# A change to a kernel

A Trainium2 kernel in raw Bass. Each change is traced through the code before it is run; then its result is given, and at the end why.

## The inputs

From the reference program:

~~~python
D_MODEL = 1024
BATCH = 1
SEQ = 256
DEPTH = 1
MLSTM_HEADS = 4
MLSTM_HEAD_DIM = D_MODEL // 8
MLSTM_WIDTH = MLSTM_HEADS * MLSTM_HEAD_DIM
HGRN_HEADS = 4
HGRN_HEAD_DIM = D_MODEL // 8
HGRN_WIDTH = HGRN_HEADS * HGRN_HEAD_DIM
MIX_WIDTH = MLSTM_WIDTH + HGRN_WIDTH
CONV_WIDTH = 4
MLSTM_CHUNK = 64
HGRN_CHUNK = 16
D_FF = ((8 * D_MODEL // 3 + 255) // 256) * 256
FFN_RESIDUAL_WEIGHT = 0.5
EPS = 1e-6
N_MOD = 9
M_NEG = -1e30
PROJ_SPLITS = [MLSTM_WIDTH, MLSTM_WIDTH, MLSTM_WIDTH, MLSTM_WIDTH, 2 * MLSTM_HEADS,
               HGRN_WIDTH, HGRN_WIDTH, HGRN_WIDTH, HGRN_WIDTH]
PROJ_WIDTH = sum(PROJ_SPLITS)
PROJ_IDX = list(np.cumsum(PROJ_SPLITS)[:-1])
CHUNK = 64
Q_BLOCK = 128
FOX_HEADS = 8
FOX_HEAD_DIM = 64
FOX_WIDTH = FOX_HEADS * FOX_HEAD_DIM
RWKV_HEADS = 8
RWKV_HEAD_DIM = 64
RWKV_WIDTH = RWKV_HEADS * RWKV_HEAD_DIM
W_LORA = 64
A_LORA = 64
G_LORA = 128
GN_EPS = 64e-5
PEER_HEADS = 8
PEER_N_KEYS = 128
PEER_N_EXPERTS = PEER_N_KEYS * PEER_N_KEYS
def setup_inputs(seed=0):
    out = dict(first_inputs(seed))
    for name, value in second_inputs(seed + 1).items():
        if name != "x":
            out[name + "_2"] = value
    return out
def setup_inputs(seed=0):
    import zlib
    import numpy as np
    out = dict(_drawn_inputs(seed))
    spreads = {}
    factors = {'ffn1_pre_g': 3.673,
     'ffn1_post_g': 4.79,
     'mix_post_g': 2.893,
     'mlstm_conv_b': 8.0,
     'mlstm_norm_g': 3.788,
     'hgrn_norm_g': 3.726,
     'ffn2_pre_g': 4.123,
     'ffn2_post_g': 5.045,
     'fox_f_bias_2': 35.128,
     'rwkv_w2_2': 8.0,
     'rwkv_k_k_2': 44.794,
     'rwkv_k_a_2': 4.348,
     'rwkv_ln_g_2': 5.377,
     'rwkv_ln_b_2': 45.225,
     'ln1_b_2': 3.945,
     'ln2_b_2': 5.685}
    for name, (base, spread) in spreads.items():
        noise = np.random.default_rng([zlib.crc32(name.encode()), seed]).standard_normal(out[name].shape)
        drawn = base * np.exp(spread * noise) if base else spread * noise
        out[name] = __import__('jax').numpy.asarray(drawn.astype(out[name].dtype))
    for name, factor in factors.items():
        out[name] = (out[name] * factor).astype(out[name].dtype)
    return out
~~~

## The kernel

This version passes the check below. Parts that the changes do not touch are left out, as marked.

~~~python
from contextlib import ExitStack
import concourse.bass as bass
import numpy as np
from concourse import mybir
ALU = mybir.AluOpType
ACT = mybir.ActivationFunctionType
F32 = mybir.dt.float32
F32R = mybir.dt.float32r
FP16 = mybir.dt.float16
U32 = mybir.dt.uint32
AX_X = mybir.AxisListType.X
P = 128
S, D, F = 256, 1024, 2816
TT, KT, FT = S // P, D // P, F // P
# ... lines 15 to 26 left out
WEIGHT_UNIT = 2.0 ** 15
# ... lines 28 to 31 left out
SLOTS, CHUNK = 4, 2048
# ... lines 33 to 89 left out
        self.banks, self.done, self.free = banks, done, free
        self.filled, self.emptied = Count(), Count()
    def take(self, pe):
        c = self.filled
        pe.wait_ge(self.free, c.at(c.n + 1))
        c.n += 1
        return self.banks[(c.n - 1) % 4]
# ... lines 97 to 102 left out
    def get(self, eng):
        c = self.emptied
        eng.wait_ge(self.done, c.at(c.n + 1))
        c.n += 1
        return self.banks[(c.n - 1) % 4]
# ... lines 108 to 126 left out
def program(nc, dram, out, where):
    ctx = ExitStack()
    with ctx:
        sems = {}
        stream = dram["stream"]
        def sem(name):
            if name not in sems:
                sems[name] = ctx.enter_context(nc.semaphore(name))
            return sems[name]
# ... lines 136 to 144 left out
        ring_flat, yT_flat, yb, field, tiny = [sb(name, [P, n]) for name, n in shared.items()]
# ... lines 146 to 149 left out
        yb = yb[:, :].rearrange("p (t d) -> p t d", t=TT)
        ring = ring_flat[:, :].rearrange("p (g n) -> p g n", g=SLOTS)
        ring_r = ring_flat_r[:, :].rearrange("p (g n) -> p g n", g=SLOTS)
        yT = yT_flat[:, :].rearrange("p (k s) -> p k s", s=S)
        y_rest, y_top = [x[:, :].rearrange("p (t k s) -> p t k s", t=TT, s=P) for x in (yT_r, yb_r)]
# ... lines 155 to 167 left out
        A = Banks(banks[:4], sem("act_bank_filled"), sem("act_bank_free"))
        V = Banks(banks[4:], sem("dve_bank_filled"), sem("dve_bank_free"))
# ... lines 170 to 192 left out
        def own_chunk(tag):
            (place, place_r, at), tops = own_at[tag]
            return place[:, at:at + CHUNK], place_r[:, at:at + CHUNK], tops
# ... lines 196 to 203 left out
        ident = cst("ident")
        ones_32 = tiny[:, KT * 32:KT * 32 + 32]
        turned_at = {}
        landed = [sem(f"chunk_landed{j}") for j in range(SLOTS)]
        begun = sem("chunk_begun")
        chunks = Count()
# ... lines 210 to 216 left out
        def a(ins):
            a_steps.n += 1
            ins.then_inc(sem("act_step"), 1)
            nc.scalar.wait_ge(sem("act_step"), a_steps.at(a_steps.n))
        def next_chunk(pe):
            g = chunks.n
            n = 16 * (g // SLOTS + 1)
            pe.wait_ge(landed[g % SLOTS], n if chunks.term is None else chunks.term * (16 // SLOTS) + n)
# ... lines 225 to 237 left out
        def top_chunk_act(act, gap=0):
            g = top_chunks.n
            n = 16 * (g // SLOTS + 1)
            act.wait_ge(landed[g % SLOTS], n if top_chunks.term is None else top_chunks.term * (16 // SLOTS) + n)
            act.wait_ge(begun, top_chunks.at(g - gap))
            top_chunks.n += 1
            weight_splits["act"].n += 1
            for half, top in enumerate(slot_of("act")):
                nc.scalar.copy(top, ring[:, g % SLOTS, half * HALF:(half + 1) * HALF]).then_inc(sem("weight_top_ready"), 1)
        def rest_chunk_dve(dve, parts=range(2)):
            c = weight_splits["dve"]
            if 0 in parts:
                rest_chunks.n += 1
                c.n += 1
            g = rest_chunks.n - 1
            for i in parts:
                top = slot_of("dve")[i]
                half = slice(i * HALF, (i + 1) * HALF)
                done = 2 * c.n - 1 + i
                dve.wait_ge(sem("weight_top_ready"), done if c.term is None else c.term * 2 + done)
                ins = nc.vector.tensor_tensor(ring_r[:, g % SLOTS, half], ring[:, g % SLOTS, half],
                                              top.bitcast(F32), ALU.subtract)
            if 1 in parts:
                ins.then_inc(weights_split, 1)
            return ins
        def next_split_chunk(pe, k_tiles):
            g, c = chunks.n, weight_splits["pe"]
            c.n += 1
            pe.wait_ge(weights_split, c.at(c.n))
            chunks.n += 1
            rest = ring_r[:, g % SLOTS, :].rearrange("p (k n) -> p k n", k=k_tiles)
            tops = [x.rearrange("p (k n) -> p k n", k=k_tiles // 2) for x in slot_of("pe")]
            return [(tops[k // (k_tiles // 2)][:, k % (k_tiles // 2), :], rest[:, k, :]) for k in range(k_tiles)]
        def own_top_act(act, tag):
            whole, _, tops = own_chunk(tag)
# ... lines 273 to 275 left out
        def own_rest_pool(pool, tag):
            whole, rest, tops = own_chunk(tag)
            for i, top in enumerate(tops):
                half = slice(i * HALF, (i + 1) * HALF)
                pool.wait_ge(sem(f"own_top_{tag}"), i + 1)
                nc.gpsimd.tensor_tensor(rest[:, half], whole[:, half], top.bitcast(F32), ALU.subtract
                                        ).then_inc(sem(f"own_split_{tag}"), 1)
# ... lines 283 to 285 left out
        def three_passes(pe, bank, stays, moves, start, stop):
            (s_top, s_rest), (m_top, m_rest) = stays, moves
            first = pe.matmul(bank, s_top, m_top, start=start, stop=False)
            pe.matmul(bank, s_top, m_rest, start=False, stop=False)
            return first, pe.matmul(bank, s_rest, m_top, start=False, stop=stop)
# ... lines 291 to 294 left out
        def rstd_dve(dst, ss, n, scale, eps, meanwhile=None):
            roots["dve"] += 1
            nc.vector.tensor_scalar(small[:, 0:n], ss, scale, eps, ALU.mult, ALU.add).then_inc(root_asked, 1)
# ... lines 298 to 306 left out
        def bank_root_act(act, end, t, need):
# ... lines 308 to 314 left out
            nc.scalar.activation(small[:, 388 + t:389 + t], small[:, 385 + 2 * t:386 + 2 * t], ACT.Sqrt, bias=small[:, 380 + t:381 + t],
                                 scale=1.0 / D).then_inc(sem("bank_root"), 1)
        def norm_root_act(act, t, ready, value):
            act.wait_ge(ready, value)
            a(nc.scalar.activation(act_junk, xh[:, t, :], ACT.Square, accum_out=small[:, 394 + t:395 + t]))
            nc.scalar.activation(small[:, 396 + t:397 + t], small[:, 394 + t:395 + t], ACT.Sqrt, bias=eps_col,
                                 scale=1.0 / D).then_inc(sem("norm_root"), 1)
# ... lines 322 to 332 left out
        def normed_dve(t, sh, tag):
            rstd = inverse_root_dve(t)
            for n in range(2):
                at = slice(n * 512, (n + 1) * 512)
                nc.vector.scalar_tensor_tensor(yb[:, t, at], yb[:, t, at], rstd, mod[:, sh, at], ALU.mult, ALU.add
                                               ).then_inc(sem(f"y_{tag}"), 1)
# ... lines 339 to 368 left out
        def layer_norm_act(act, order):
            for t, n in order:
# ... lines 371 to 377 left out
                else:
# ... lines 379 to 385 left out
                    nc.scalar.activation(small[:, 396 + t:397 + t], small[:, 394 + t:395 + t], ACT.Sqrt,
                                         bias=ln_eps_col, scale=1.0 / D).then_inc(sem("norm_root"), 1)
# ... lines 388 to 394 left out
        def centred_dve(dve, t, gain):
            means["dve"] += 1
            dve.wait_ge(sem("mean_known"), means["dve"])
            nc.vector.scalar_tensor_tensor(yb[:, t, :], xh[:, t, :], small[:, 406 + t:407 + t], gain, ALU.add, ALU.mult)
        def layer_out_dve(t, shift, tag):
            rstd = inverse_root_dve(t)
            for n in range(2):
                at = slice(n * 512, (n + 1) * 512)
                nc.vector.scalar_tensor_tensor(xh[:, t, at], yb[:, t, at], rstd, shift[:, at], ALU.mult, ALU.add
                                               ).then_inc(sem(f"y_{tag}"), 1)
# ... lines 405 to 411 left out
            nc.vector.memset(small[:, 509:510], 0.0).then_inc(V.free, 2)
        def busy_pe(pe, queue, n):
            c = queue.filled
            pe.wait_ge(queue.free, c.at(c.n + 1))
# ... lines 416 to 422 stand in the diff
            for t in range(TT):
                busy_pe(pe, A, WAITED[tag][t])
                for k in range(0, KT, 4):
                    pe.wait_ge(sem(ready or f"y_{tag}"), 2 * t + k // 4 + 1 if tag in IN_HALVES else t + 1)
                    bank = A.take(pe)
                    for j in range(4):
                        ins = pe.transpose(bank[:, j * P:(j + 1) * P], src[:, t, (k + j) * P:(k + j + 1) * P],
                                           ident)
                    ins.then_inc(A.done, 1)
            if WAITED[tag][2]:
                busy_pe(pe, V, WAITED[tag][2])
        def turn_split_act(act, tokens=range(TT)):
            for t in tokens:
                for k in range(0, KT, 4):
                    bank = A.get(act)
                    nc.scalar.copy(y_top[:, t, k:k + 4, :], bank[:, :].rearrange("p (j s) -> p j s", j=4)
                                   ).then_inc(sem("y_top_ready"), 1)
        turns = Count()
        def turn_split_dve(dve, first_bank, parts=range(2 * TT)):
            for i in parts:
# ... lines 443 to 446 left out
                nc.vector.tensor_tensor(y_rest[:, t, k:k + 4, :], bank[:, :].rearrange("p (j s) -> p j s", j=4),
                                        y_top[:, t, k:k + 4, :].bitcast(F32), ALU.subtract).then_inc(A.free, 1)
        def moving_pe(pe, queue, k_tiles=KT, src=None):
            src = yT if src is None else src
            two = [queue.take(pe), queue.take(pe)]
            for c in range(0, k_tiles, 4):
                w = next_chunk(pe)[:, :].rearrange("p (k n) -> p k n", k=4)
                for t in range(TT):
                    for k in range(4):
                        ins = pe.matmul(two[t][:, :], src[:, c + k, t * P:(t + 1) * P], w[:, k, :],
                                        start=(c + k == 0), stop=(c + k == k_tiles - 1))
                        if t == 0 and k == 0:
                            ins.then_inc(begun, 1)
                    if c + k == k_tiles - 1:
                        ins.then_inc(queue.done, 1)
        def staying_pe(pe, queue, src=None):
            src = yT if src is None else src
            bank = queue.take(pe)
            w = next_chunk(pe)[:, :].rearrange("p (k n) -> p k n", k=KT)
            for j in range(2):
                for k in range(KT):
                    ins = pe.matmul(bank[:, j * S:(j + 1) * S], w[:, k, j * P:(j + 1) * P], src[:, k, :],
                                    start=(k == 0), stop=(k == KT - 1))
                    if j == 0 and k == 0:
                        ins.then_inc(begun, 1)
            ins.then_inc(queue.done, 1)
        def moving_split_pe(pe, queue):
            two = [queue.take(pe), queue.take(pe)]
            for c in range(0, KT, 4):
                w = next_split_chunk(pe, 4)
                for t in range(TT):
                    for k in range(4):
                        first, last = three_passes(pe, two[t][:, :], (y_top[:, t, c + k, :], y_rest[:, t, c + k, :]), w[k],
                                                   c + k == 0, c + k == KT - 1)
                        if t == 0 and k == 0:
                            first.then_inc(begun, 1)
                    if c + k == KT - 1:
                        last.then_inc(queue.done, 1)
        def staying_split_pe(pe, queue):
            bank = queue.take(pe)
            w = next_split_chunk(pe, KT)
            for j in range(2):
                for k in range(KT):
                    first, last = three_passes(pe, bank[:, j * S:(j + 1) * S].rearrange("p (t s) -> p t s", t=TT),
                                               [x[:, j * P:(j + 1) * P] for x in w[k]],
                                               (y_top[:, :, k, :], y_rest[:, :, k, :]), k == 0, k == KT - 1)
# ... lines 493 to 498 stand in the diff
            rest = rest.rearrange("p (k n) -> p k n", k=KT)
            tops = [x.rearrange("p (k n) -> p k n", k=KT // 2) for x in tops]
            pe.wait_ge(sem(f"own_split_{tag}"), 2)
            pe.wait_ge(A.free, turned - 1)
            bank = queue.take(pe)
            for j in range(2):
                for k in range(KT):
                    if j == 0 and k == KT // 2:
                        pe.wait_ge(A.free, turned)
                    at = slice(j * P, (j + 1) * P)
                    _, last = three_passes(pe, bank[:, j * S:(j + 1) * S].rearrange("p (t s) -> p t s", t=TT),
                                           (tops[k // 4][:, k % 4, at], rest[:, k, at]),
                                           (y_top[:, :, k, :], y_rest[:, :, k, :]), k == 0, k == KT - 1)
            last.then_inc(queue.done, 1)
        def output_pe(pe, stage, tag):
            chunk_at[stage] = chunks.n
            split_stage("pe", stage)
            four = [V.take(pe) for _ in range(4)]
            def part(w, n, t, c):
                for k in range(4):
                    first, last = three_passes(pe, four[2 * t + n][:, :], (y_top[:, t, c + k, :], y_rest[:, t, c + k, :]), w[k],
# ... lines 520 to 523 left out
            for c in (0, 4):
                w = next_split_chunk(pe, 4)
                for t in range(TT):
                    pe.wait_ge(A.free, turned_at[tag] + 4 + 2 * t + c // 4 + 1)
                    first, last = part(w, 0, t, c)
                    if t == 0:
                        first.then_inc(begun, 1)
# ... lines 531 to 533 left out
            for t in range(TT):
                for c in (0, 4):
                    first, last = part(w[c // 4], 1, t, c)
                    if t == c // 4:
                        first.then_inc(begun, 1)
                    if c:
                        last.then_inc(V.done, 1)
        V_seen, V_end, chunk_at = {}, {}, {"ffn1": 2 * 4}
        silu_c = tiny[:, 0:KT * 32].rearrange("p (k n) -> p k n", k=KT)
        ADA, ADA_FIRST = N_MOD * D // 512, 4
        FIRST_ROWS = [2, 3, 0, 1]
        HOSTED = [4, 5, 6, 7, 8, 9]
        LOOPED = {0: 12, 2: 13, 4: 14, 5: 15}
        BEHIND = {"ffn1": (10, 11), "mix": (16, 17)}
# ... lines 548 to 552 left out
        def first_rows_pe(pe, bank, tile, c):
# ... lines 554 to 556 left out
            for k in range(4):
                ins = pe.matmul(bank[32 * k:32 * k + 32, :], silu_c[:, 4 * c + k, :], w[:, k, :],
                                start=(c == 0 and k > 0), stop=(c == 1))
                if k == 0:
                    ins.then_inc(begun, 1)
            if c == 1:
                ins.then_inc(A.done, 1)
        def first_sum_pe(pe, bank, tile, queue=A):
# ... lines 565 to 571 left out
        def ada_groups_pe(pe, tile, halves=(0, 1)):
            if 0 in halves:
                ada_groups_pe.bank = A.take(pe)
            bank = ada_groups_pe.bank
            for c in halves:
                w = next_chunk(pe)[:, :].rearrange("p (k n) -> p k n", k=4)
                for k in range(4):
                    ins = pe.matmul(bank[32 * k:32 * k + 32, :], silu_c[:, 4 * c + k, :], w[:, k, :],
                                    start=(c == 0), stop=(c == 1 and k > 0))
                    if k == 0:
                        ins.then_inc(begun, 1)
            if 1 not in halves:
                return
            pe.matmul(bank[0:32, :], ones_32, arena1[:, tile * 512:(tile + 1) * 512], start=False, stop=True
                      ).then_inc(A.done, 1)
        def ada_sum_pe(pe, tile, but=0):
# ... lines 588 to 646 left out
        def ada_dve(dve):
# ... lines 648 to 660 left out
            for n in range(2):
# ... lines 662 to 668 left out
                if n == 1:
                    split_stage("dve", "ffn")
                    rest_chunks.n = chunk_at["ffn1"]
                    rest_chunk_dve(dve, (0,)).then_inc(sem("first_half_split"), 1)
# ... lines 673 to 677 left out
        def first_turn_dve(dve, i):
# ... lines 679 to 682 left out
            nc.vector.tensor_tensor(y_rest[:, t, k:k + 4, :], bank[:, :].rearrange("p (j s) -> p j s", j=4),
                                    y_top[:, t, k:k + 4, :].bitcast(F32), ALU.subtract).then_inc(V.free, 1)
# ... lines 685 to 690 left out
        def ada_behind_sums_act(act, where):
            for tile in BEHIND[where]:
                ada_sum_act(act, tile)
            mark(f"rows_behind_{where}", A.free, 4 + A.emptied.n)
# ... lines 695 to 737 left out
        def first_tile_pe(pe, queue):
            turned = V.filled.n + 4
            rest = ring_r[:, chunks.n % SLOTS, :].rearrange("p (k n) -> p k n", k=KT)
            tops = [x.rearrange("p (k n) -> p k n", k=KT // 2) for x in top_slot("ffn", 0)]
            bank = queue.take(pe)
            for half in range(2):
# ... lines 744 to 749 left out
                for j in range(2):
                    at = slice(j * P, (j + 1) * P)
                    for k in range(half * 4, half * 4 + 4):
# ... lines 753 to 755 left out
                        if j == k == 0:
                            first.then_inc(begun, 1)
            last.then_inc(queue.done, 1)
        def ffn_pe(pe, tag):
# ... lines 760 to 796 left out
            for g in range(FT // 2 - 2):
                w = next_split_chunk(pe, 2)
                for t in range(TT):
# ... lines 800 to 802 left out
                    if t == 0:
                        first.then_inc(begun, 1)
# ... lines 805 to 807 left out
            for t in range(TT):
                for i in range(2):
                    first = down_part(last_two[i], FT // 2 - 2 + i, t)
                    if t == i:
                        first.then_inc(begun, 1)
# ... lines 813 to 827 left out
        def ffn_act(act, tag):
# ... lines 829 to 831 left out
            filled = Count()
            filled.n = V_seen[tag]
            def gate(g, j):
# ... lines 835 to 839 left out
                act.wait_ge(V.done, filled.at(filled.n))
# ... lines 841 to 880 left out
        mix2_rows = 2 * ADA + FT + FT // 2 + 6 + 10 + 4 + FT + FT // 2
# ... lines 882 to 939 left out
        v_m = arena3[:, 0:1024].rearrange("p (t w) -> p t w", t=TT)
# ... lines 941 to 959 left out
        t_ax, t_e, t_l, t_lf, t_b, t_x, t_nm, t_m, t_den, t_em, t_rec = [
# ... lines 961 to 970 left out
        def narrow_pe(pe, n):
            bank = V.take(pe)
            for t in range(TT):
                both = bank[:, 2 * t * n:2 * (t + 1) * n].rearrange("p (x n) -> p x n", x=2)
                for k in range(KT):
                    at = slice(k * n, (k + 1) * n)
                    pe.matmul(both, y_top[:, t, k, :], narrow_parts[:, :, at], start=(k == 0), stop=False)
                    last = pe.matmul(both[:, 0, :], y_rest[:, t, k, :], narrow_top[:, at], start=False, stop=(k == KT - 1))
# ... lines 979 to 981 left out
        def cumulate_pe(pe, ready, lf, n):
            pe.wait_ge(sem(ready), 1)
# ... lines 984 to 987 left out
        def rows_pe(pe, ready, x, heads):
            pe.wait_ge(sem(ready), 1)
            for h in range(0, heads, 2):
                bank = V.take(pe)
                for j in range(2):
                    for t in range(TT):
                        ins = pe.transpose(bank[:, j * S + t * P:j * S + (t + 1) * P],
                                           x[:, t, h + j:h + j + 1].broadcast_to([P, P]), ident)
                ins.then_inc(V.done, 1)
# ... lines 997 to 1017 stand in the diff
                bank = A.take(pe)
                for h in range(HEADS):
                    ins = pe.transpose(bank[:, h * P:(h + 1) * P], hk_tok[:, t, h * P:(h + 1) * P], ident)
                ins.then_inc(A.done, 1)
            values_w = []
            def values_piece(i):
                t, n = divmod(i, 2)
                bank = V.take(pe)
                if i == 0:
                    values_w.extend(next_split_chunk(pe, 4))
                for k in range(KT):
                    if i == 0 and k == 4:
                        values_w.extend(next_split_chunk(pe, 4))
                    first, last = three_passes(pe, bank[:, 0:S], (y_top[:, t, k, :], y_rest[:, t, k, :]),
                                               [x[:, n * S:(n + 1) * S] for x in values_w[k]], k == 0, k == KT - 1)
                    if (i, k) in ((0, 0), (3, 4)):
                        first.then_inc(begun, 1)
# ... lines 1035 to 1091 left out
            def read_out(i):
# ... lines 1093 to 1097 left out
                read_at[i] = V.filled.n
# ... lines 1099 to 1104 left out
            for i in range(HEADS * TT):
# ... lines 1106 to 1110 left out
                if i in LOOPED:
                    ada_groups_pe(pe, LOOPED[i])
# ... lines 1113 to 1117 left out
            turn_pe(pe, yb, "mixed")
            output_pe(pe, "w_out", "mixed")
            V_end["mix"] = V.filled.n
            ada_groups_pe(pe, BEHIND["mix"][0])
        def mix_act(act):
# ... lines 1123 to 1128 stand in the diff
                nc.scalar.copy(conv_in[:, 2 * c:2 * c + 2, PAD:], bank[:, :].rearrange("p (j s) -> p j s", j=2)
# ... lines 1130 to 1140 stand in the diff
                                     ACT.Silu).then_inc(A.free, 1)
                top_chunk_act(act)
            top_chunk_act(act)
            for t in range(TT):
                bank = A.get(act)
                nc.scalar.activation(f_tok[:, t, :], bank[:, :], ACT.Sigmoid).then_inc(A.free, 1)
# ... lines 1147 to 1153 stand in the diff
                nc.scalar.activation(mixg[:, t, 0:W1], bank[:, :], ACT.Sigmoid).then_inc(A.free, 1)
            top_chunk_act(act)
            def conv_silu(h):
                act.wait_ge(sem("conv_done"), 5 + h)
                for c in (h, HEADS + h):
                    ins = nc.scalar.activation(qk_ch[:, c, :], qk_ch[:, c, :], ACT.Silu, bias=col("conv_b")[:, c:c + 1])
# ... lines 1160 to 1162 left out
            top_chunk_act(act)
            act.wait_ge(sem("conv_done"), 8)
            top_chunk_act(act, 1)
# ... lines 1166 to 1176 left out
            for h in range(HEADS):
                nc.scalar.activation(dm[:, h, 0:P], dm[:, h, 0:P], ACT.Exp, bias=t_nm[:, 0, h:h + 1])
                nc.scalar.activation(dm[:, h, P:3 * P], dm[:, h, P:3 * P], ACT.Exp, bias=t_nm[:, 1, h:h + 1]
                                     ).then_inc(sem("m_weights"), 1)
            nc.scalar.activation(t_em, t_nm, ACT.Exp).then_inc(sem("m_weights"), 1)
# ... lines 1182 to 1189 left out
            def decay_exp(i):
                e = decayed[i % 2][:, 0].rearrange("p l s -> p (l s)")
                for a0, b0 in ((0, 512), (512, NL * P)) + (((NL * P, NL * P + 2 * P),) if i % TT else ()):
                    bank = A.get(act)
                    nc.scalar.activation(e[:, a0:b0], bank[:, 0:b0 - a0], ACT.Exp).then_inc(A.free, 1)
# ... lines 1195 to 1243 left out
            act.wait_ge(begun, chunk_at["w_out"] + 2)
# ... lines 1245 to 1251 left out
            tops_behind_own_act("ffn", "ffn2")
        def mix_pool(pool):
            pool.wait_ge(sem("masks_in"), 16)
            pool.wait_ge(begun, chunk_at["mix"] + 2)
# ... lines 1256 to 1262 left out
            for t in range(TT):
                y, gain = [x[:, t, 0:W1].rearrange("p (h w) -> p h w", w=P) for x in (yb, mixg)]
# ... lines 1265 to 1271 left out
            for t in range(TT):
                y = yb[:, t, W1:W1 + heads * P].rearrange("p (h w) -> p h w", w=P)
                rstd = head_rstd[:, 8:8 + TT * heads].rearrange("p (h t) -> p t h", t=TT)[:, t, :]
                nc.gpsimd.tensor_tensor(y, y, rstd.unsqueeze(2).broadcast_to([P, heads, P]), ALU.mult).then_inc(sem("h_scaled"), 1)
        def mix_dve(dve):
# ... lines 1277 to 1284 stand in the diff
            vec.scalar_tensor_tensor(t_ax, gate8[:, :, HEADS:], -1.0, gate8[:, :, HEADS:], ALU.mult, ALU.max).then_inc(sem("m_gates"), 1)
            rest_chunk_dve(dve)
            dve.wait_ge(sem("norms_in"), 16)
            dve.wait_ge(sem("masks_in"), 16)
            vec.tensor_tensor(lb, norms[:, D:D + W1], norms[:, D + W1:D + 2 * W1], ALU.subtract
                              ).then_inc(sem("lb_diff"), 1)
# ... lines 1291 to 1296 stand in the diff
                w = lambda j: col("conv_w")[:, j * 8 + c:j * 8 + c + 1]
                v(vec.tensor_scalar(qk_ch[:, c, :], conv_in[:, c, 0:S], w(0), None, ALU.mult))
                for j in (1, 2):
                    v(vec.scalar_tensor_tensor(qk_ch[:, c, :], conv_in[:, c, j:j + S], w(j), qk_ch[:, c, :],
                                               ALU.mult, ALU.add))
                vec.scalar_tensor_tensor(qk_ch[:, c, :], conv_in[:, c, 3:3 + S], w(3), qk_ch[:, c, :],
                                         ALU.mult, ALU.add).then_inc(sem("conv_done"), 1)
                if c % 2:
                    rest_chunk_dve(dve)
            for _ in range(2):
                rest_chunk_dve(dve)
# ... lines 1308 to 1311 left out
            rest_chunk_dve(dve)
            dve.wait_ge(sem("lb_ready"), 1)
            v(vec.tensor_scalar(one_lb, lb, -1.0, 1.0, ALU.mult, ALU.add))
            await_mark(dve, "forget")
            wide = lambda r: r.unsqueeze(1).broadcast_to([P, TT, W1])
            v(vec.tensor_tensor(f_tok, f_tok, wide(one_lb), ALU.mult))
# ... lines 1318 to 1327 stand in the diff
                    x, b, d = bank[:, j * S:(j + 1) * S], t_b[:, :, h + j], dm[:, h + j, :]
                    vec.scalar_tensor_tensor(d[:, 0:P], x[:, 0:P], b[:, 0:1], cst("causal"), ALU.add, ALU.add)
                    vec.tensor_scalar(d[:, P:2 * P], x[:, 0:P], b[:, 1:2], None, ALU.add)
# ... lines 1331 to 1337 stand in the diff
            vec.tensor_scalar(t_nm, t_m, -1.0, None, ALU.mult).then_inc(sem("m_max"), 1)
            for _ in range(2):
                rest_chunk_dve(dve)
            for what, h in M_SEQ:
# ... lines 1342 to 1391 left out
            def take_out(i):
# ... lines 1393 to 1396 left out
                if i < last - 1:
                    dve.wait_ge(sem("h_squared"), i + 1)
                    bank = V.get(dve)
                    vec.tensor_tensor(yb[:, t, at], bank[:, 0:P], mixg[:, t, at], ALU.mult).then_inc(V.free, 1)
# ... lines 1401 to 1500 left out
        def fox_exp_act(act, s):
            for h in (s, s + 1):
                act.wait_ge(sem("fox_max"), h + 1)
                for t, a0, b0 in ((0, 0, P), (1, P, 3 * P)):
                    ins = nc.scalar.activation(fdm[:, h, a0:b0], fdm[:, h, a0:b0], ACT.Exp,
                                               bias=f_nm[:, t, h:h + 1], accum_out=f_den[:, t, h:h + 1])
# ... lines 1507 to 1539 left out
        def two(bank):
# ... lines 1541 to 1641 left out
        def inverse_pe(pe, g, step):
            wait_emptied(pe, f"square{g}_{step - 1}")
            wait_emptied(pe, f"u{g}" if step == 1 else f"inverse{g}_{step - 1}")
# ... lines 1645 to 1883 left out
        def mix2_pe(pe):
# ... lines 1885 to 1932 left out
            def fox_part(i):
# ... lines 1934 to 1939 left out
                for k in range(4):
                    ins = pe.matmul(bank[:, :], yf[:, k, t * P:(t + 1) * P], fox_chunk[n][:, k, :], start=(k == 0), stop=(k == 3))
                    if t == k == 0:
                        ins.then_inc(begun, 1)
# ... lines 1944 to 1947 left out
            def merge_part(n, t):
                bank = V.take(pe)
                for k in range(4):
                    ins = pe.matmul(bank[:, :], yr[:, k, t * P:(t + 1) * P], chunk_two[n][:, k, :], start=(k == 0), stop=(k == 3))
                    if k == 0 and t == n:
                        ins.then_inc(begun, 1)
# ... lines 1954 to 1965 left out
        def mix2_act(act):
# ... lines 1967 to 1969 left out
            for c in range(11):
                bank = A.get(act)
                if c < 7:
                    at = (2 * c - 2) % 14
                    nc.scalar.copy(raw[:, at:at + 2, 1:], two(bank)).then_inc(A.free, 1)
                    mark(f"raw{c}", A.free, 4 + A.emptied.n)
                else:
                    nc.scalar.copy(half(fqk, c - 7), two(bank)).then_inc(A.free, 1)
                top_chunk_act(act)
                if c == 0:
                    act.wait_ge(sem("f_gates"), 1)
                    a(nc.scalar.activation(f_e, f_ax, ACT.Exp, scale=-1.0))
                    nc.scalar.activation(f_l, f_e, ACT.Ln, bias=1.0).then_inc(sem("f_log"), 1)
# ... lines 1983 to 1986 left out
                if c in (3, 4):
                    dst, bias = ((lw, "w0"), (ai, "a0"))[c - 3]
                    for i in range(2):
                        bank = A.get(act)
                        for j in range(2):
                            ins = nc.scalar.activation(dst[:, 2 * i + j, :], bank[:, j * S:(j + 1) * S], ACT.Sigmoid,
                                                       bias=col(bias)[:, 2 * i + j:2 * i + j + 1])
                        ins.then_inc(A.free, 1)
                    mark("decay_and_a", A.free, 4 + A.emptied.n)
                if c == 5:
                    for i in range(2):
                        bank = A.get(act)
                        nc.scalar.copy(half(g_c, i), two(bank)).then_inc(A.free, 1)
                if c == 7:
                    for i in range(2):
                        bank = A.get(act)
                        nc.scalar.activation(half(tmp, i), two(bank), ACT.Sqrt).then_inc(A.free, 1)
# ... lines 2004 to 2016 left out
            nc.scalar.activation(cs, cs, ACT.Exp, scale=-1.0).then_inc(sem("rw_exps"), 1)
# ... lines 2018 to 2051 left out
        def mix2_dve(dve):
# ... lines 2053 to 2158 left out
            for i in range(2):
                bank = V.get(dve)
                vec.tensor_tensor(half(bonus, i), half(v_c, i), two(bank), ALU.mult).then_inc(V.free, 1)
            def fox_part(i):
# ... lines 2163 to 2167 left out
                vec.tensor_tensor(yb[:, t, at], gates2[:, t, at], bank[:, :], ALU.mult).then_inc(V.free, 1)
# ... lines 2169 to 2213 left out
        def take(n):
            scratch["at"] += n
            assert EARLY * S <= scratch["at"] <= HID
            return field[:, scratch["at"] - n:scratch["at"]]
# ... lines 2218 to 2272 left out
        def peer_pe(pe):
# ... lines 2274 to 2282 left out
            for t in range(TT):
                for h0 in range(0, NH2, 4):
# ... lines 2285 to 2287 left out
                    for h in range(h0, h0 + 4):
                        ins = pe.matmul(bank[:, (h - h0) * P:(h - h0 + 1) * P], qT[:, h, t * P:(t + 1) * P], keys[:, h, :],
                                        start=True, stop=True)
                        if t == h == 0:
                            ins.then_inc(begun, 1)
# ... lines 2293 to 2311 left out
            def u_tile(tile):
# ... lines 2313 to 2318 left out
                top, rest = [x[:, slot, :].rearrange("p (k n) -> p k n", k=KT) for x in (expert_top, expert_rest)]
# ... lines 2320 to 2395 left out
        def peer_act(act):
            turn_split_act(act)
            top_chunk_act(act)
            for c in range(8):
                bank = A.get(act)
                nc.scalar.copy(qT[:, 2 * c:2 * c + 2, :], two(bank)).then_inc(A.free, 1)
                if c < 6:
                    top_chunk_act(act)
            tops = Count()
            def top_expert():
# ... lines 2406 to 2410 left out
                act.wait_ge(expert_landed[n % E_SLOTS], full if tops.term is None else tops.term * (16 // E_SLOTS) + full)
                if n >= 3:
                    act.wait_ge(expert_begun, tops.at(n - 2))
                tops.n += 1
                nc.scalar.copy(expert_top[:, n % E_SLOTS, :], expert_w[:, n % E_SLOTS, :]).then_inc(expert_top_ready, 1)
            act.wait_ge(begun, stream.shape[0] - len(own_at) - 2 * len(HOSTED))
# ... lines 2417 to 2444 left out
            def group_act(tile, group):
                act.wait_ge(V.done, seen["groups"] + group + 1)
                bank = V.banks[(seen["groups"] + group) % 4]
                nc.scalar.activation(hidden[:, tile:NKEY, group * GROUP:(group + 1) * GROUP],
                                     bank[:, :].rearrange("p (q k) -> p k q", q=GROUP)[:, tile:NKEY, :], ACT.Copy,
                                     scale=1.0 / WEIGHT_UNIT).then_inc(sem("late_stored"), 1)
            for what, tile, group in merged_items():
# ... lines 2452 to 2455 left out
                if what == "E":
                    act.wait_ge(sem("best_ready"), 1)
                    nc.scalar.activation(best[:, :], best[:, :], ACT.Exp).then_inc(sem("best_exp"), 1)
# ... lines 2459 to 2596 left out
        def peer_pool(pool):
# ... lines 2598 to 2606 left out
            tops = Count()
            def h_split_tile(g, j):
                pool.wait_ge(expert_begun, tops.at(NKEY + tops.n))
                b = tops.n % 2
                tops.n += 1
                src = hidden[:, bass.ds(g, 1), :].rearrange("p o s -> p (o s)")
                nc.gpsimd.tensor_copy(h_top[:, b, :], src).then_inc(h_top_ready, 1)
                pool.wait_ge(h_top_ready, tops.at(tops.n))
                pool.sem_inc(sem("h_rest_asked"), 1)
                nc.gpsimd.tensor_tensor(h_rest[:, b, :], src, h_top[:, b, :].bitcast(F32), ALU.subtract
                                        ).then_inc(h_split, 1)
            loop(pool, NKEY - 4, 4, h_split_tile, [(tops, 4)])
# ... lines 2619 to 2624 left out
        ffn1_at += range(2 * ADA + len(ffn1_at), 2 * ADA + FT + FT // 2)
        rest_at = 2 * ADA + FT + FT // 2
        tile_at = lambda tiles: [ada_at[2 * i + c] for i in tiles for c in range(2)]
        source = tile_at(FIRST_ROWS)
# ... lines 2629 to 2636 stand in the diff
        source += [*range(mix2_rows + 11, mix2_rows + 29), *range(mix2_rows + 30, stream.shape[0])]
        assert sorted(source + list(own_rows.values()) + tile_at(HOSTED)) == list(range(stream.shape[0]))
        assert len(source) % SLOTS == 0
        row_behind = [split_at[0] + i + 1 for i in ROW_BEHIND]
        own_behind = {split_at[FT + 4]: "mix", source.index(rest_at + 16) + 3: "ffn2", source.index(rest_at + 21) + 16: "mix2",
                      source.index(mix2_rows + 25) + 3: "peer"}
        @block.sync
        def _(sp):
            sp.dma_start(cols[:, :], dram["cols"]).then_inc(sem("cols_in"), 16)
            for g in range(SLOTS):
                sp.dma_start(ring[:, g, :], stream[source[g]]).then_inc(landed[g], 16)
                if g == 1:
                    sp.dma_start(const[:, 0:2 * P], dram["const"][:, 0:2 * P]).then_inc(sem("const_in"), 16)
            for g in range(SLOTS, len(source)):
                if g == 29:
                    sp.dma_start(const[:, 2 * P:], dram["const"][:, 2 * P:]).then_inc(sem("masks_in"), 16)
                sp.wait_ge(begun, g - 2)
                sp.dma_start(ring[:, g % SLOTS, :], stream[source[g]]).then_inc(landed[g % SLOTS], 16)
# ... lines 2655 to 2660 left out
                if g in own_behind:
# ... lines 2662 to 2664 left out
                    sp.dma_start(own_chunk(tag)[0], stream[own_rows[tag]]).then_inc(sem(f"own_landed_{tag}"), 16)
            sp.wait_ge(begun, len(source) - 3)
            sp.dma_start(numbers, dram["numbers"].partition_broadcast(P)).then_inc(sem("numbers_in"), 16)
            for g in range(E_SLOTS):
                sp.wait_ge(begun, len(source) - 2 + g // 2)
# ... lines 2670 to 2681 left out
        def _(pe):
# ... lines 2683 to 2689 left out
        def _(act):
# ... lines 2691 to 2700 left out
        def _(pool):
# ... lines 2702 to 2711 left out
        def _(dve):
# ... lines 2713 to 2775 left out
~~~

## The check

Each version is built for the chip and then run in the instruction-level simulator with its race detector on. The run must end, and the outputs must be finite and agree with the reference within bounds. A version can fail by a data race, a semaphore race, a deadlock, NaN or inf, wrong values, a read of memory that it has not written, or a refusal by the build. The simulator fills memory that was never written with NaN and refuses most reads of bytes that still belong to an earlier tile.

## Change 1, to the kernel above

~~~diff
--- before.py
+++ after.py
@@ -416,7 +416,7 @@
             for _ in range(n):
                 pe.matmul(queue.banks[c.n % 4][:, 0:P], ident, ident, start=True, stop=True)
         IN_HALVES = ("mix", "ffn2", "mix2", "peer")
-        WAITED = {"mix": (0, 11, 0), "ffn2": (0, 8, 0), "mix2": (0, 4, 5), "merged": (0, 0, 3), "peer": (0, 13, 4),
+        WAITED = {"mix": (0, 0, 0), "ffn2": (0, 8, 0), "mix2": (0, 4, 5), "merged": (0, 0, 3), "peer": (0, 13, 4),
                   "mixed": (0, 0, 0)}
         def turn_pe(pe, src, tag, ready=None):
             turned_at[tag] = A.filled.n
@@ -493,6 +493,40 @@
                     if j == 0 and k == 0:
                         first.then_inc(begun, 1)
             last.then_inc(queue.done, 1)
+        def enter_moving_pe(pe, src, tag, meanwhile, ready=None):
+            turned_at[tag] = A.filled.n
+            split = A.filled.n + 4
+            _, rest, tops = own_chunk(tag)
+            rest = rest.rearrange("p (k n) -> p k n", k=4)
+            tops = [x.rearrange("p (k n) -> p k n", k=2) for x in tops]
+            two = []
+            for t in range(TT):
+                busy_pe(pe, A, WAITED[tag][t])
+                for k in range(0, KT, 4):
+                    pe.wait_ge(sem(ready or f"y_{tag}"), 2 * t + k // 4 + 1)
+                    bank = A.take(pe)
+                    for j in range(4):
+                        ins = pe.transpose(bank[:, j * P:(j + 1) * P], src[:, t, (k + j) * P:(k + j + 1) * P], ident)
+                    ins.then_inc(A.done, 1)
+                if t == 0:
+                    two.append(V.take(pe))
+                    pe.wait_ge(sem(f"own_split_{tag}"), 2)
+                else:
+                    two.append(V.take(pe))
+                    meanwhile()
+                pe.wait_ge(A.free, split + 2 * t + 1)
+                for k in range(4):
+                    three_passes(pe, two[t][:, :], (y_top[:, t, k, :], y_rest[:, t, k, :]), (tops[k // 2][:, k % 2, :], rest[:, k, :]),
+                                 k == 0, False)
+            chunk_at[tag] = chunks.n
+            w = next_split_chunk(pe, 4)
+            for t in range(TT):
+                pe.wait_ge(A.free, split + 2 * t + 2)
+                for k in range(4):
+                    first, last = three_passes(pe, two[t][:, :], (y_top[:, t, 4 + k, :], y_rest[:, t, 4 + k, :]), w[k], False, k == 3)
+                    if t == 0 and k == 0:
+                        first.then_inc(begun, 1)
+                last.then_inc(V.done, 1)
         def own_split_pe(pe, queue, tag):
             turned = turned_at[tag] + 8
             _, rest, tops = own_chunk(tag)
@@ -997,21 +1031,17 @@
         def mix_pe(pe):
             ada_groups_pe(pe, BEHIND["ffn1"][0])
             split_stage_behind_own("pe", "mix")
-            turn_pe(pe, yb, "mix")
-            ada_groups_pe(pe, BEHIND["ffn1"][1])
-            chunk_at["mix"] = chunks.n
-            own_split_pe(pe, A, "mix")
+            enter_moving_pe(pe, yb, "mix", lambda: ada_groups_pe(pe, BEHIND["ffn1"][1]))
             ada_behind_sums_pe(pe, "ffn1")
             pe.wait_ge(sem("masks_in"), 16)
             pe.wait_ge(sem("narrow_mix"), 1)
             narrow_pe(pe, 8)
-            for _ in range(5):
+            for _ in range(6):
                 staying_split_pe(pe, A)
             moving_split_pe(pe, A)
             cumulate_pe(pe, "m_logf", t_lf, HEADS)
-            moving_split_pe(pe, V)
+            moving_split_pe(pe, A)
             rows_pe(pe, "m_x", t_x, HEADS)
-            moving_split_pe(pe, A)
             moving_split_pe(pe, A)
             pe.wait_ge(sem("hk_ready"), 1)
             for t in range(TT):
@@ -1123,6 +1153,12 @@
             turn_split_act(act, (1,))
             top_chunk_act(act)
             late_groups_act(act, "ffn1")
+            top_chunk_act(act)
+            ada_behind_sums_act(act, "ffn1")
+            act.wait_ge(sem("m_gates"), 1)
+            a(nc.scalar.activation(t_e, t_ax, ACT.Exp, scale=-1.0))
+            nc.scalar.activation(t_l, t_e, ACT.Ln, bias=1.0).then_inc(sem("m_log"), 1)
+            top_chunk_act(act)
             act.wait_ge(sem("conv_pad"), 1)
             for c in range(4):
                 bank = A.get(act)
@@ -1130,11 +1166,6 @@
                                ).then_inc(A.free, 1)
                 mark(f"conv_in{c}", A.free, 4 + A.emptied.n)
                 top_chunk_act(act)
-                if c == 0:
-                    ada_behind_sums_act(act, "ffn1")
-                    act.wait_ge(sem("m_gates"), 1)
-                    a(nc.scalar.activation(t_e, t_ax, ACT.Exp, scale=-1.0))
-                    nc.scalar.activation(t_l, t_e, ACT.Ln, bias=1.0).then_inc(sem("m_log"), 1)
             for c in range(2):
                 bank = A.get(act)
                 nc.scalar.activation(hq_ch[:, 2 * c:2 * c + 2, :], bank[:, :].rearrange("p (j s) -> p j s", j=2),
@@ -1147,7 +1178,7 @@
             mark("forget", A.free, 4 + A.emptied.n)
             act.wait_ge(sem("lb_diff"), 1)
             nc.scalar.activation(lb, lb, ACT.Sigmoid).then_inc(sem("lb_ready"), 1)
-            for _ in range(4):
+            for _ in range(2):
                 top_chunk_act(act)
             for t in range(TT):
                 bank = A.get(act)
@@ -1277,8 +1308,12 @@
             vec = nc.vector
             turn_split_dve(dve, turned_at["mix"], (1, 2, 3))
             vec.memset(conv_in[:, :, 0:PAD], 0.0).then_inc(sem("conv_pad"), 1)
+            rest_chunk_dve(dve)
             narrow_split_dve(col("w_mif"), "mix")
             rest_chunk_dve(dve)
+            for t in range(TT):
+                bank = V.get(dve)
+                vec.tensor_copy(v_m[:, t, :], bank[:, :]).then_inc(V.free, 1)
             bank = V.get(dve)
             narrow_sum_dve(gate8, bank, col("gate_b"))
             V.through(dve)
@@ -1291,6 +1326,7 @@
             dve.wait_ge(sem("m_log"), 1)
             vec.scalar_tensor_tensor(t_lf, gate8[:, :, HEADS:], 0.0, t_l, ALU.min, ALU.subtract
                                      ).then_inc(sem("m_logf"), 1)
+            rest_chunk_dve(dve)
             for c in range(8):
                 if c % 2 == 0:
                     await_mark(dve, f"conv_in{c // 2}")
@@ -1318,10 +1354,6 @@
             v(vec.tensor_tensor(f_tok, f_tok, wide(lb), ALU.add))
             rest_chunk_dve(dve)
             vec.tensor_scalar(hk_tok, f_tok, -1.0, 1.0, ALU.mult, ALU.add).then_inc(sem("hk_ready"), 1)
-            for t in range(TT):
-                bank = V.get(dve)
-                vec.tensor_copy(v_m[:, t, :], bank[:, :]).then_inc(V.free, 1)
-            rest_chunk_dve(dve)
             for h in range(0, HEADS, 2):
                 bank = V.get(dve)
                 for j in range(2):
@@ -1331,7 +1363,8 @@
                     ins = vec.scalar_tensor_tensor(d[:, 2 * P:3 * P], x[:, P:S], b[:, 1:2], cst("causal"),
                                                    ALU.add, ALU.add)
                 ins.then_inc(V.free, 1)
-                rest_chunk_dve(dve)
+                if h == 0:
+                    rest_chunk_dve(dve)
             V.through(dve)
             vec.tensor_reduce(t_m[:, 0, :], dm[:, :, 0:P], AX_X, ALU.max)
             v(vec.tensor_reduce(t_m[:, 1, :], dm[:, :, P:3 * P], AX_X, ALU.max))
@@ -2629,8 +2662,8 @@
         for i in range(FT + FT // 2):
             source.append(ffn1_at[i])
         source += tile_at(BEHIND["ffn1"])
-        own_rows = {"mix": rest_at, "ffn2": rest_at + 20, "mix2": mix2_rows + 10, "peer": mix2_rows + 29}
-        source += [rest_at + i for i in (*range(1, 12), 14, 15, 12, 13)]
+        own_rows = {"mix": rest_at + 8, "ffn2": rest_at + 20, "mix2": mix2_rows + 10, "peer": mix2_rows + 29}
+        source += [rest_at + i for i in (9, *range(8), 10, 11, 14, 15, 12, 13)]
         source += tile_at(LOOPED.values()) + list(range(rest_at + 16, rest_at + 20)) + tile_at(BEHIND["mix"])
         source += range(rest_at + 21, mix2_rows)
         source += [mix2_rows + i for i in (4, 5, 6, 7, 8, 9, 0, 1, 2, 3)]
~~~

### Trace

1. Hunks in diff order.
   - `WAITED["mix"]` becomes (0, 0, 0), so the filler matmuls before the turn of t=1 go.
   - New `enter_moving_pe`: transposes in four A banks, two V banks, the own chunk viewed as k=4, one ring chunk, `begun`, `V.done`.
   - `mix_pe`: this replaces `turn_pe`, tile 11 and `own_split_pe`; six staying chunks instead of five; three moving chunk pairs, all on A.
   - `mix_act`: two tops, the behind-sums and the gate exp/ln move ahead of the conv loop; `range(4)` becomes `range(2)`.
   - `mix_dve`: `v_m` copies move ahead of the narrow bank; two `rest_chunk_dve` calls are added and two removed.
   - `own_rows["mix"]` becomes rest_at+8 and `source` is reordered.

2. Stream order. Old list: 11+4 = 15 rows, own row 0. New list: 9, 0..7, 10, 11, 14, 15, 12, 13 = 15 rows, own row 8. The sorted assert holds, and the length and all later indices are unchanged. With M = `chunk_at["mix"]` (set after tile 11, as before), M is row 9, M+1..M+6 are rows 0..5, M+7,8 are rows 6,7, M+9,10 are rows 10,11, M+11,12 are rows 14,15, and M+13,14 are rows 12,13. PE takes one chunk, six staying, three pairs, then two for the values: 1+6+6+2 = 15. Each row keeps its old consumer: rows 8,9 gave `v_m`, and still do. Closed.

3. Own chunk shape. `own_split_pe` read row 0 as k=8 of 256 columns. Row 8 is a moving chunk, k=4 of 512, as in `moving_split_pe`. Each top is HALF = 1024 columns, viewed as k=2 of 512, indexed `tops[k // 2][:, k % 2, :]`. Row 8 supplies k 0..3 and row 9 supplies 4..7, paired with `y_top[:, t, 4 + k, :]`. The operands come from the same float32r views as before. Closed.

4. PSUM. Each `two[t]` is a whole V bank. The start flag is set at k==0 of the own half only; the ring half passes False, and stop is at k==3. Between them, tile 11 starts a group in an A bank. The Trainium skill's PSUM page says `first_mm` clears only its own bank, so neither open sum is cleared. Each bank's last matmul increments `V.done`, bank of t=0 first, matching the DVE gets.

5. A thresholds. With n = `A.filled.n` at entry, `split` = n+4. Free counts run four ahead of emptied banks: n+5 means the first turned bank is split, n+6 the second, n+7 the third, n+8 the fourth. The reads need t0/k0-3 (n+5), t1/k0-3 (n+7), t0/k4-7 (n+6), t1/k4-7 (n+8). The code waits split+1, split+3, split+2, split+4. Each read is covered.

6. Could the free of tile 11 stand in for a DVE split at n+7 or n+8? The old code took tile 11 at the same place in A and then waited `turned - 1` = n+7 and `turned` = n+8, so the numbers agree. The body of `late_groups_act` is left out. In the new code n+8 is also preceded by `next_split_chunk`, which waits for rest M, and DVE issues rest M after parts 1, 2, 3. So n+8 is not weaker; n+7 faces the same increments as before. Tile 10 must be free before the turn of t=1 finishes, since t1's second half takes its bank.

7. Does PE block itself by waiting at t=0 before transposing t=1? It needs `own_split_mix` at 2, one V bank and n+5. Part 0 of the DVE turn is outside `mix_dve`, and `turn_split_act` of t=0 is outside `mix_act`, which opens with (1,). No `own_top_act` appears in the printed start of `mix_act`, so it comes earlier. The pool's share cannot stand behind `pool.wait_ge(begun, chunk_at["mix"] + 2)`, as the old own matmuls came before that count. The own DMA hangs on ffn1 chunk FT+4 = 26 of 33. None of these needs the t=1 transposes. Closed on the printed lines.

8. V queue. PE order: v_m two, narrow, cumulate, rows two. DVE order: v_m two, narrow, cumulate (in 1308 to 1311, left out, but its place is unchanged), rows two. A queue: turn four, tile 11, sums, staying six, moving pairs. Act: late groups, sums, conv four, hq two, `f_tok`, `mixg`. Orders agree and totals match (own+5 staying became 6).

9. Tops and rests. Act visible tops: old 1+4+2+1+4+1+1+1 = 15; new 1+1+1+4+2+1+2+1+1+1 = 15. DVE rests: new 1+1+1+1+4+2+1+1+1+2 = 15. The last top, with gap 1, keeps its index M+14, so slot parity stands.

10. Cycle test. Top g waits `begun` ≥ g, that is chunk g-1 begun.
   - Top M waits tile 11's second chunk; rest M follows the turns; chunk M begins.
   - Late groups, then top M+1. DVE does narrow_split, then rest M+1. PE does sums and narrow, then chunk M+1.
   - DVE copies `v_m`, sums the gates and raises `m_gates` before rest M+2. Act needs `m_gates` before top M+2: no circle, since rest M+2 comes after that increment.
   - Act's ln raises `m_log` before top M+2; DVE then writes `t_lf`, and rest M+3 needs the conv copy of chunk M+1 and chunk M+2 begun, which rest M+2 allows.

11. Middle and last trips. The conv loop's await `conv_in0` needs chunk M+1; rest M+4 needs the copy of M+2 and chunk M+3 begun, which rest M+3 allows. Rest M+7 needs hq of M+5 and chunk M+6. Rest M+9 lets PE pass cumulate into M+9. Top M+10 stands after `f_tok` (M+7,8 done). Rest M+11 precedes `hk_ready`; rows come after M+9,10. Rest M+12 at h==0 needs `mixg` and chunk M+11 begun, whose rest is done. Rests M+13,14 keep their place. No cycle.

12. Ring reuse. SP reloads at `begun` ≥ g-2; row 9's matmuls all precede the next chunk's first, and the Trainium skill's TensorE page gives in-order matmul completion. Closed.

13. Early `v_m`. `arena3[:, 0:1024]` is now written before gates and conv. If the own chunk lay there, both `V.done` increments come after the own reads of their token, and the second copy after all; the first copy follows `two[0]`'s stop, while t=1's own matmuls precede the ring pass, so they are finished too. Other tenants of that range are left out. The pool's wait at M+2 still implies own and narrow reads done.

14. Weighing. Counts, thresholds, queue orders and shapes all close. The riskiest access is the early write of `v_m`, ordered after all own matmuls by `last.then_inc(V.done, 1)`; next is the wait at t=0, closed by the own split standing outside `mix_act`. What remains open is aliasing in unseen lines. The forecast is a pass.

Verdict before the run: it passes the check (chance of passing: 80 in 100).

### Result

The version passed the check. It also gave the right result on a Trainium2 chip.

## Why change 1 passed

A near version failed with a data race:

~~~text
RaceCondition: Single-core race (core 0)
WRITE(ring_rounded) without proper synchronization with prior op READ(ring) which is PE instruction #1424, but this WRITE is only synchronized with PE instructions through #1420.
Prior Instruction I-2043 :  PE Matmult wait:S[chunk_landed0]>=192 out=[dt.float32@bank1_set:[[512, 32], [1, 512]]] in=[dt.float32@ring_set:[[8192, 128], [1, 512]], dt.float32@tiny_set+128:[[512, 128], [1, 32]]] start_tensor_calc=False stop_tensor_calc=False tile_size=(128, 32) tile_position=(0, 0)  update:S[chunk_begun]++1
[cut]
~~~

From that version to this one:

~~~diff
--- before.py
+++ after.py
@@ -519,4 +519,5 @@
                     three_passes(pe, two[t][:, :], (y_top[:, t, k, :], y_rest[:, t, k, :]), (tops[k // 2][:, k % 2, :], rest[:, k, :]),
                                  k == 0, False)
+            chunk_at[tag] = chunks.n
             w = next_split_chunk(pe, 4)
             for t in range(TT):
@@ -1031,5 +1032,4 @@
             ada_groups_pe(pe, BEHIND["ffn1"][0])
             split_stage_behind_own("pe", "mix")
-            chunk_at["mix"] = chunks.n + 1
             enter_moving_pe(pe, yb, "mix", lambda: ada_groups_pe(pe, BEHIND["ffn1"][1]))
             ada_behind_sums_pe(pe, "ffn1")
~~~

The easiest place to break is the chunk index from which the mix stage starts its splits. Tile 11 now runs inside `enter_moving_pe` as `meanwhile()`, so the index must count both of its chunks; here it is taken after it: `chunk_at[tag] = chunks.n` just before `w = next_split_chunk(pe, 4)`.

Count: first rows 8 chunks, ffn1 33, tile 10 chunks 41 and 42, tile 11 chunks 43 and 44, so row 9 is chunk 45. The near version took `chunks.n + 1` before the call, 43 + 1 = 44.

Its message fits. `chunk_landed0>=192` is 16 * (44 // 4 + 1) in slot 0, chunk 44. A 32-column matmul with start and stop False that increments `chunk_begun` is the first matmul of tile 11's second half. The split, beginning one chunk early, wrote `ring_rounded` over that slot. Likely the top for g = 44 had waited only for `begun` at 44, the first matmul of chunk 43, four matmuls earlier: #1420 against #1424. The code that hands `chunk_at["mix"]` to the splitters is left out, so that link is likely.

With 45, the split writes slot 1, which tile 11's second half does not read. The rule is the code's own chunk count; the race is the message's.

The trace in hindsight. The forecast was right. Step 2 decides it: M is set after tile 11 and every row keeps its consumer; step 9 then matches 15 tops and 15 rests to 15 chunks. Neither step tests the line that sets M as a risk; step 14 ranks the early `v_m` write and the t=0 wait above it, while the near version broke on M. Steps 6, 7, 8 and 13 lean on left-out lines: the late groups, the own top and the meaning of `split_at`, the cumulate's place, and the tenants of `arena3`. The pass removes the doubt about a race or deadlock there in the simulated run, and the chip run gave the right result.

To carry over. When a block that consumes ring chunks moves inside a helper, recompute the chunk index that other engines start from at its new place, and check which slot and whose reads an index one too low would hit.
